# Deferred low-half splits of the left operand sums in the down-projection loop of the Vector engine, and their ordering

A Trainium2 kernel in raw Bass, reviewed for correctness before it was run.

## The reference

~~~python
import math, functools
import jax, jax.numpy as jnp
from jax import lax
import numpy as np
D_MODEL = 1024
BATCH = 1
SEQ = 1024
DEPTH = 1
DEC_BATCH = 8
DEC_SEQ = 8
PAST_LEN = 256
PAGE_SIZE = 128
D_MIX = D_MODEL
D_CONV = D_MIX // 2
CONV_W = 3
N_HEADS = 8
HEAD_DIM = (D_MIX - D_CONV) // N_HEADS
N_IDX_HEADS = 8
IDX_DIM = 64
TOPK_MAX = 256
Q_BLOCK = 128
ROPE_THETA = 10000.0
N_MEM = 256
MEM_HEADS = 4
MEM_HEAD_DIM = D_MODEL // MEM_HEADS
D_FF = 2816
EPS = 1e-6
ATTN_SCALE = HEAD_DIM ** -0.5
MEM_SCALE = MEM_HEAD_DIM ** -0.5
IDX_SCALE = (N_IDX_HEADS * IDX_DIM) ** -0.5
PROJ_SIZES = (D_CONV, D_CONV, D_CONV, N_HEADS * HEAD_DIM, N_HEADS * HEAD_DIM, N_HEADS * HEAD_DIM, N_IDX_HEADS * IDX_DIM, IDX_DIM, N_IDX_HEADS)
D_IN = 3 * D_CONV + 3 * N_HEADS * HEAD_DIM + N_IDX_HEADS * IDX_DIM + IDX_DIM + N_IDX_HEADS
kernel_name = 'hybrid_conv_dsa_memory_convffn_step'
def rms_norm(x, g):
    xf = x.astype(jnp.float32)
    y = xf * lax.rsqrt(jnp.mean(xf * xf, axis=-1, keepdims=True) + EPS)
    return (y * g.astype(jnp.float32)).astype(x.dtype)
def rope(x, pos):
    d = x.shape[-1]
    half = d // 2
    inv = jnp.exp(jnp.arange(half, dtype=jnp.float32) * (-2.0 * math.log(ROPE_THETA) / d))
    ang = pos.astype(jnp.float32)[:, None] * inv[None, :]
    shape = (ang.shape[0],) + (1,) * (x.ndim - 3) + (half,)
    cos = jnp.cos(ang).reshape(shape)
    sin = jnp.sin(ang).reshape(shape)
    xf = x.astype(jnp.float32)
    x1, x2 = xf[..., :half], xf[..., half:]
    return jnp.concatenate([x1 * cos - x2 * sin, x2 * cos + x1 * sin], axis=-1).astype(x.dtype)
def causal_dwconv3(u, prev, w):
    t = u.shape[1]
    ext = jnp.concatenate([prev.astype(u.dtype), u], axis=1)
    y = sum(ext[:, j:j + t] * w[j] for j in range(CONV_W))
    return y, ext[:, t:]
def split_projection(z, pos, q_g, k_g):
    b, t = z.shape[:2]
    cuts = np.cumsum(PROJ_SIZES)[:-1].tolist()
    cb, cc, ch, q, k, v, qi, ki, iw = jnp.split(z, cuts, axis=-1)
    q = rope(rms_norm(q.reshape(b, t, N_HEADS, HEAD_DIM), q_g), pos)
    k = rope(rms_norm(k.reshape(b, t, N_HEADS, HEAD_DIM), k_g), pos)
    v = v.reshape(b, t, N_HEADS, HEAD_DIM)
    qi = rope(qi.reshape(b, t, N_IDX_HEADS, IDX_DIM), pos)
    ki = rope(ki, pos)
    return cb, cc, ch, q, k, v, qi, ki, iw
def indexer_scores(qi, iw, ki):
    dots = jnp.einsum('bthd,bsd->bths', qi, ki, preferred_element_type=jnp.float32)
    return jnp.einsum('bths,bth->bts', jax.nn.relu(dots), iw.astype(jnp.float32)) * IDX_SCALE
def prompt_sparse_attention(q, k, v, qi, ki, iw):
    b, s = q.shape[:2]
    topk = min(TOPK_MAX, s // 4)
    key_pos = jnp.arange(s)
    gather_rows = jax.vmap(lambda rows, idx: rows[idx])
    def block(i):
        t0 = i * Q_BLOCK
        qb = lax.dynamic_slice_in_dim(q, t0, Q_BLOCK, axis=1)
        qib = lax.dynamic_slice_in_dim(qi, t0, Q_BLOCK, axis=1)
        iwb = lax.dynamic_slice_in_dim(iw, t0, Q_BLOCK, axis=1)
        q_pos = t0 + jnp.arange(Q_BLOCK)
        sc = indexer_scores(qib, iwb, ki)
        sc = jnp.where(key_pos[None, None, :] <= q_pos[None, :, None], sc, -jnp.inf)
        _, sel = lax.top_k(sc, topk)
        valid = sel <= q_pos[None, :, None]
        ks = gather_rows(k, sel)
        vs = gather_rows(v, sel)
        logits = jnp.einsum('bthd,btkhd->bthk', qb, ks, preferred_element_type=jnp.float32) * ATTN_SCALE
        p = jax.nn.softmax(jnp.where(valid[:, :, None, :], logits, -jnp.inf), axis=-1)
        o = jnp.einsum('bthk,btkhd->bthd', p.astype(vs.dtype), vs)
        return o.reshape(b, Q_BLOCK, N_HEADS * HEAD_DIM)
    out = lax.map(block, jnp.arange(s // Q_BLOCK))
    return out.transpose(1, 0, 2, 3).reshape(b, s, N_HEADS * HEAD_DIM)
def sample_sparse_attention(q, k, v, qi, ki, iw, pool_k, pool_v, pool_idx_k, page_table):
    b, t = q.shape[:2]
    past = page_table.shape[1] * PAGE_SIZE
    topk = min(TOPK_MAX, (past + t) // 4)
    ki_past = pool_idx_k[page_table].reshape(b, past, IDX_DIM).astype(ki.dtype)
    ki_all = jnp.concatenate([ki_past, ki], axis=1)
    q_pos = past + jnp.arange(t)
    key_pos = jnp.arange(past + t)
    sc = indexer_scores(qi, iw, ki_all)
    sc = jnp.where(key_pos[None, None, :] <= q_pos[None, :, None], sc, -jnp.inf)
    _, sel = lax.top_k(sc, topk)
    in_past = sel < past
    logical = jnp.minimum(sel, past - 1)
    phys = jax.vmap(lambda pt, idx: pt[idx])(page_table, logical // PAGE_SIZE)
    off = logical % PAGE_SIZE
    kp = pool_k[phys, off]
    vp = pool_v[phys, off]
    new_pos = past + jnp.arange(t)
    sel_new = jnp.any(sel[..., None] == new_pos, axis=2)
    sel_new = sel_new & (new_pos[None, None, :] <= q_pos[None, :, None])
    lp = jnp.einsum('bthd,btkhd->bthk', q, kp, preferred_element_type=jnp.float32)
    ln = jnp.einsum('bthd,bjhd->bthj', q, k, preferred_element_type=jnp.float32)
    logits = jnp.concatenate([lp, ln], axis=-1) * ATTN_SCALE
    mask = jnp.concatenate([in_past, sel_new], axis=-1)[:, :, None, :]
    p = jax.nn.softmax(jnp.where(mask, logits, -jnp.inf), axis=-1).astype(v.dtype)
    o = (jnp.einsum('bthk,btkhd->bthd', p[..., :topk], vp.astype(v.dtype))
         + jnp.einsum('bthj,bjhd->bthd', p[..., topk:], v))
    return o.reshape(b, t, N_HEADS * HEAD_DIM)
def mixer_sublayer(h, pos, conv_prev, attend, g, w_in, conv_w, q_g, k_g, w_out):
    xn = rms_norm(h, g)
    cb, cc, ch, q, k, v, qi, ki, iw = split_projection(xn @ w_in, pos, q_g, k_g)
    conv_out, conv_state = causal_dwconv3(cc * ch, conv_prev, conv_w)
    att = attend(q, k, v, qi, ki, iw)
    y = jnp.concatenate([cb * conv_out, att.astype(h.dtype)], axis=-1) @ w_out
    return h + y, conv_state, k, v, ki
def memory_kv(mem, g_src, w_kv, k_g):
    b, m, _ = mem.shape
    mk, mv = jnp.split(rms_norm(mem, g_src) @ w_kv, 2, axis=-1)
    mk = rms_norm(mk.reshape(b, m, MEM_HEADS, MEM_HEAD_DIM), k_g)
    return mk, mv.reshape(b, m, MEM_HEADS, MEM_HEAD_DIM)
def memory_sublayer(h, mk, mv, g, w_q, q_g, w_o):
    b, t, _ = h.shape
    q = rms_norm((rms_norm(h, g) @ w_q).reshape(b, t, MEM_HEADS, MEM_HEAD_DIM), q_g)
    logits = jnp.einsum('bthd,bmhd->bhtm', q, mk, preferred_element_type=jnp.float32) * MEM_SCALE
    p = jax.nn.softmax(logits, axis=-1).astype(mv.dtype)
    o = jnp.einsum('bhtm,bmhd->bthd', p, mv).reshape(b, t, MEM_HEADS * MEM_HEAD_DIM)
    return h + (o @ w_o).astype(h.dtype)
def ffn_sublayer(h, prev, g, w_gu, conv_w, conv_b, w_down):
    gate, up = jnp.split(rms_norm(h, g) @ w_gu, 2, axis=-1)
    gate_c, state = causal_dwconv3(gate, prev, conv_w)
    return h + (jax.nn.silu(gate_c + conv_b) * up) @ w_down, state
def setup_inputs(seed: int = 0) -> dict:
    key = jax.random.key(seed)
    ks = jax.random.split(key, 32)
    def nrm(i, shape, scale):
        return jax.random.normal(ks[i], shape, jnp.float32) * scale
    def gain(i, n):
        return 1.0 + 0.1 * jax.random.normal(ks[i], (DEPTH, n), jnp.float32)
    n_pages = PAST_LEN // PAGE_SIZE
    n_used = DEC_BATCH * n_pages
    n_pool = n_used + n_used // 4
    page_table = jax.random.permutation(ks[0], n_pool)[:n_used].reshape(DEC_BATCH, n_pages).astype(jnp.int32)
    return {
        'x_prompt': nrm(1, (BATCH, SEQ, D_MODEL), 1.0),
        'x_sample': nrm(2, (DEC_BATCH, DEC_SEQ, D_MODEL), 1.0),
        'cache_k': nrm(3, (DEPTH, n_pool, PAGE_SIZE, N_HEADS, HEAD_DIM), 1.0),
        'cache_v': nrm(4, (DEPTH, n_pool, PAGE_SIZE, N_HEADS, HEAD_DIM), 1.0),
        'cache_idx_k': nrm(5, (DEPTH, n_pool, PAGE_SIZE, IDX_DIM), 1.0),
        'state_conv_mix': nrm(6, (DEPTH, DEC_BATCH, CONV_W - 1, D_CONV), 1.0),
        'state_conv_ffn': nrm(7, (DEPTH, DEC_BATCH, CONV_W - 1, D_FF), 1.0),
        'cache_mem_k': nrm(8, (DEPTH, DEC_BATCH, N_MEM, MEM_HEADS, MEM_HEAD_DIM), 1.0),
        'cache_mem_v': nrm(9, (DEPTH, DEC_BATCH, N_MEM, MEM_HEADS, MEM_HEAD_DIM), 1.0),
        'page_table': page_table,
        'mem_prompt': nrm(10, (BATCH, N_MEM, D_MODEL), 1.0),
        'g_mix': gain(11, D_MODEL),
        'w_in': nrm(12, (DEPTH, D_MODEL, D_IN), D_MODEL ** -0.5),
        'conv_mix_w': nrm(13, (DEPTH, CONV_W, D_CONV), CONV_W ** -0.5),
        'q_norm_g': gain(14, HEAD_DIM),
        'k_norm_g': gain(15, HEAD_DIM),
        'w_out': nrm(16, (DEPTH, D_MIX, D_MODEL), D_MIX ** -0.5),
        'g_mem': gain(17, D_MODEL),
        'g_mem_src': gain(18, D_MODEL),
        'w_q_mem': nrm(19, (DEPTH, D_MODEL, MEM_HEADS * MEM_HEAD_DIM), D_MODEL ** -0.5),
        'w_kv_mem': nrm(20, (DEPTH, D_MODEL, 2 * MEM_HEADS * MEM_HEAD_DIM), D_MODEL ** -0.5),
        'mq_norm_g': gain(21, MEM_HEAD_DIM),
        'mk_norm_g': gain(22, MEM_HEAD_DIM),
        'w_o_mem': nrm(23, (DEPTH, MEM_HEADS * MEM_HEAD_DIM, D_MODEL), (MEM_HEADS * MEM_HEAD_DIM) ** -0.5),
        'g_ffn': gain(24, D_MODEL),
        'w_gu': nrm(25, (DEPTH, D_MODEL, 2 * D_FF), D_MODEL ** -0.5),
        'conv_ffn_w': nrm(26, (DEPTH, CONV_W, D_FF), CONV_W ** -0.5),
        'conv_ffn_b': nrm(27, (DEPTH, D_FF), 0.02),
        'w_down': nrm(28, (DEPTH, D_FF, D_MODEL), D_FF ** -0.5),
    }
def reference(x_prompt, x_sample, cache_k, cache_v, cache_idx_k, state_conv_mix, state_conv_ffn,
              cache_mem_k, cache_mem_v, page_table, mem_prompt,
              g_mix, w_in, conv_mix_w, q_norm_g, k_norm_g, w_out,
              g_mem, g_mem_src, w_q_mem, w_kv_mem, mq_norm_g, mk_norm_g, w_o_mem,
              g_ffn, w_gu, conv_ffn_w, conv_ffn_b, w_down):
    b, s, _ = x_prompt.shape
    past = page_table.shape[1] * PAGE_SIZE
    pos_p = jnp.arange(s)
    pos_s = past + jnp.arange(x_sample.shape[1])
    zero_mix = jnp.zeros((b, CONV_W - 1, D_CONV), x_prompt.dtype)
    zero_ffn = jnp.zeros((b, CONV_W - 1, D_FF), x_prompt.dtype)
    hp, hs = x_prompt, x_sample
    kp_l, vp_l, ikp_l, cmp_l, cfp_l, mkp_l, mvp_l = [], [], [], [], [], [], []
    ks_l, vs_l, iks_l, cms_l, cfs_l = [], [], [], [], []
    for l in range(DEPTH):
        hp, c_mix, k_new, v_new, ik_new = mixer_sublayer(
            hp, pos_p, zero_mix, prompt_sparse_attention,
            g_mix[l], w_in[l], conv_mix_w[l], q_norm_g[l], k_norm_g[l], w_out[l])
        mk, mv = memory_kv(mem_prompt, g_mem_src[l], w_kv_mem[l], mk_norm_g[l])
        hp = memory_sublayer(hp, mk, mv, g_mem[l], w_q_mem[l], mq_norm_g[l], w_o_mem[l])
        hp, c_ffn = ffn_sublayer(hp, zero_ffn, g_ffn[l], w_gu[l], conv_ffn_w[l], conv_ffn_b[l], w_down[l])
        kp_l.append(k_new); vp_l.append(v_new); ikp_l.append(ik_new)
        cmp_l.append(c_mix); cfp_l.append(c_ffn); mkp_l.append(mk); mvp_l.append(mv)
        attend_s = functools.partial(sample_sparse_attention, pool_k=cache_k[l], pool_v=cache_v[l],
                                     pool_idx_k=cache_idx_k[l], page_table=page_table)
        hs, c_mix_s, k_s, v_s, ik_s = mixer_sublayer(
            hs, pos_s, state_conv_mix[l], attend_s,
            g_mix[l], w_in[l], conv_mix_w[l], q_norm_g[l], k_norm_g[l], w_out[l])
        hs = memory_sublayer(hs, cache_mem_k[l], cache_mem_v[l], g_mem[l], w_q_mem[l], mq_norm_g[l], w_o_mem[l])
        hs, c_ffn_s = ffn_sublayer(hs, state_conv_ffn[l], g_ffn[l], w_gu[l], conv_ffn_w[l], conv_ffn_b[l], w_down[l])
        ks_l.append(k_s); vs_l.append(v_s); iks_l.append(ik_s); cms_l.append(c_mix_s); cfs_l.append(c_ffn_s)
    return (hp, hs,
            jnp.stack(kp_l), jnp.stack(vp_l), jnp.stack(ikp_l), jnp.stack(cmp_l), jnp.stack(cfp_l),
            jnp.stack(mkp_l), jnp.stack(mvp_l),
            jnp.stack(ks_l), jnp.stack(vs_l), jnp.stack(iks_l), jnp.stack(cms_l), jnp.stack(cfs_l))
_drawn_inputs = setup_inputs
def setup_inputs(seed=0):
    import zlib
    import numpy as np
    out = dict(_drawn_inputs(seed))
    spreads = {}
    factors = {'q_norm_g': 5.189, 'g_mem': 6.254, 'mq_norm_g': 6.235, 'conv_ffn_b': 6.641}
    for name, (base, spread) in spreads.items():
        noise = np.random.default_rng([zlib.crc32(name.encode()), seed]).standard_normal(out[name].shape)
        drawn = base * np.exp(spread * noise) if base else spread * noise
        out[name] = __import__('jax').numpy.asarray(drawn.astype(out[name].dtype))
    for name, factor in factors.items():
        out[name] = (out[name] * factor).astype(out[name].dtype)
    return out
~~~

## The kernel before

This version failed with a data race:

~~~text
RaceCondition: Single-core race (core 0)
READ(arena) without proper synchronization with prior op WRITE(arena) which is DVE instruction #1800, but this READ is only synchronized with DVE instructions through #1794.
Prior Instruction I-22199 : DVE TensorTensor wait:S[sd_sum]>=19 out=[dt.bfloat16@arena_set+70400:[[106784, 128], [1, 512]]] in=[dt.float32@arena_set+30720:[[53392, 128], [1, 512]], dt.float16@arena_set+16384:[[106784, 128], [1, 512]]] op=AluOpType.subtract  update:S[sa_tt]++1
Current Instruction I-14261 :  PE Matmult out=[dt.float32@PS_set+2048:[[4096, 128], [1, 512]]] in=[dt.float16@arena_set+76032:[[106784, 128], [1, 512]], dt.bfloat16@arena_set+70400:[[106784, 128], [1, 128]]] start_tensor_calc=False stop_tensor_calc=False tile_size=(128, 128) tile_position=(0, 0) 
~~~

Parts that the change does not touch are left out, as marked.

~~~python
from contextlib import ExitStack
import math
import numpy as np
import concourse.bass as bass
from concourse import mybir
F32 = mybir.dt.float32
F16 = mybir.dt.float16
BF16 = mybir.dt.bfloat16
I32 = mybir.dt.int32
I8 = mybir.dt.int8
ALU = mybir.AluOpType
ACT = mybir.ActivationFunctionType
AX = mybir.AxisListType
P = 128
D = 1024
KT = D // P
SEQ = 1024
DEC_B, DEC_T = 8, 8
NS = DEC_B * DEC_T
T = SEQ + NS
NT = 9
NB = SEQ // P
PAST, PAGE = 256, 128
NPG = PAST // PAGE
N_POOL = 20
H, HD = 8, 64
DA = H * HD
DC = 512
NC_T = DC // P
D_IN = 3656
TC = T // 4
MH, MD = 4, 256
NMEM = 256
DFF = 2816
FT = DFF // P
TOPK = 256
S_KEYS = PAST + DEC_T
TOPK_S = S_KEYS // 4
EPS = 1e-6
ATT_SCALE = HD ** -0.5
MEM_SCALE = MD ** -0.5
IDX_SCALE = (H * HD) ** -0.5
NEG = -3.0e38
TINY = 2.0 ** -126
MASKED = -1.0e30
GW = SEQ + 2 + DEC_B * (DEC_T + 2)
CW = GW - 2
SB0 = SEQ + 2
STR = DEC_T + 2
DIAG = NS + DEC_T
QM = 4 * (DEC_B * NS + 2 * DEC_T) + 8
RADIX = (2, 3, 4, 5, 6, 7)
RDVE, NR = 3, len(RADIX)
BITS = 32
PARTS_SAMPLE, PARTS_ATT = (1, 2), 1
QB, KB, VB, QIB, KIB = 1536, 2048, 2560, 3072, 3584
# ... lines 57 to 64 left out
def build(nc, io):
    ctx = ExitStack()
    with ctx:
# ... lines 68 to 79 left out
        on |= {"f_t": ("s4_ev", 36), "n3_chi": ("s3_relu", 48), "n3_cs": ("s2_ss", 18), "fw_sum": ("topk", 7),
               "as_sum": ("sd_mm", DEC_B), "as_hi": ("sd_sum", DEC_B), "as_lo": ("sa_tt", DEC_B),
               "ws_sum": ("sv_used", DEC_B), "ws_hi": ("v_mm", NT), "ws_lo": ("q_ht", 4), "ws_part": ("qi_ht", H + 1),
               "rs_ld0": ("selc", 48), "rs_ld1": ("sel_ld", 16), "f_c22": ("rx_cand", 33), "n3_clo": ("v_lo", 9), "f_r": ("at_max", 64), "f_part": ("at_n", NB),
# ... lines 84 to 96 left out
        def sem(name):
            name = on.get(name, (name, 0))[0]
            if name not in sems:
                sems[name] = ctx.enter_context(nc.semaphore(name))
# ... lines 101 to 103 left out
        def sb(name, shape, dt):
            return ctx.enter_context(nc.sbuf_tensor(name, shape, dt))
# ... lines 106 to 142 left out
        PS = ctx.enter_context(nc.psum_tensor("PS", [P, 8, 512], F32))
# ... lines 144 to 214 left out
        MKR = len(mkpages)
# ... lines 216 to 223 left out
        KH, HB = FT // 2, FT // 2 * 512 * 2
# ... lines 225 to 261 left out
        class Weights:
            def __init__(self, name, chunks, used, odd=99, own=None):
                self.name, self.chunks, self.used, self.odd, self.own = name, chunks, used, odd, own or {}
            def slot(self, n):
                return (n + (n >= self.odd)) % 2
# ... lines 267 to 312 left out
        A_QI, A_KI, A_V, A_CONV, A_Q, A_K = 0, 1, 2, 3, 7, 8
        A = Weights("wa", [(w_in[:, a:b], b - a) for a, b in ((QIB, QIB + 512), (KIB, D_IN), (VB, VB + 512))]
# ... lines 315 to 320 left out
        B = Weights("wb", [(w_kv[:, c * 512:c * 512 + 512], 512) for c in range(4)]
# ... lines 322 to 324 left out
        C = Weights("wc", [(w_o[:, c * 512:c * 512 + 512], 512) for c in range(2)], None)
# ... lines 326 to 395 left out
        ITEMS = [(A_QI, 0)] + [it for j in range(1, NT) for it in ((A_QI, j), (A_KI, j - 1))] + [(A_KI, NT - 1)]
        ITEMS += [(c, j) for c in (A_Q, A_K) for j in range(NT)]
        NI = len(ITEMS)
        NI1 = 2 * NT
        STORED = [k for k, (c, j) in enumerate(ITEMS) if c in (A_KI, A_K)]
        def group(L):
            return 0 if L < NI1 else 1
        TURN_LAG = 3
        def stores_of_slot(k):
            return len([m for m in STORED if m % 3 == k % 3 and m < k])
        def split_items(L):
            return len([k for k in range(L) if ITEMS[k][1] < NB or ITEMS[k][0] in (A_Q, A_K)])
        DOTS = [(i, hh) for i in range(2, NB) for hh in range(H)]
        ND = len(DOTS)
        L4 = [(f, t, g) for f in range(NC_T) for t in range(3) for g in range(3)]
        VSTEPS = NT * KT
# ... lines 412 to 415 left out
        ATT = [(i, hh) for i in reversed(range(NB)) for hh in range(H)]
        NA = len(ATT)
# ... lines 418 to 438 left out
        B_KV, B_OUT, B_Q = 0, 4, 6
        L6 = [(c, j) for c in range(2) for j in range(NT)]
        TILE_ORDER = [NB] + [4 * half + p for p in range(4) for half in range(2)]
        L8 = [(0, j) for j in range(NT)] + [(1, j) for j in TILE_ORDER]
        M3, M4, M1, M5, M7, M6, M2 = range(7)
        SUMMED = (M3, M4, M1, M7, M6)
        WSUMMED = (M1, M7, M2, M6, M5)
# ... lines 446 to 470 left out
        LOUT = [(0, j) for j in reversed(range(NT))] + [(1, j) for j in range(NT)]
        OUT_FROM, NEARLY = 36, 8
# ... lines 473 to 478 left out
        NM = Norm("nm", [P, P], lambda j: memx[:, j, :], xm_hi, xm_lo,
# ... lines 480 to 494 left out
        h3 = nc.dram_tensor("h3_scratch", [T, D], F32, kind="Internal").ap()
        FIRSTS, CONSTS = 2, 13
        P1, P5, P2, P6, P4, P7, P3 = range(7)
        LEFT = [(f11_hi, f11_lo), (x1_hi, x1_lo), (f12_hi, f12_lo), (f11_hi, f11_lo), (f22_hi, f22_lo), (x1_hi, x1_lo),
                (f11_hi, f11_lo)]
        LEFT_SUM = {P5: 0, P6: 1, P7: 2, P3: 3}
        CHAIN = (P1, P6, P7)
        BANKS = [(6, 7, 2, 3) if i in CHAIN else (4, 5, 0, 1) for i in range(7)]
        C11, C21, C12, C22 = range(4)
        ADDED = [(C11,), (C12, C22), (C11,), (C12,), (C21,), (C21, C22), (C12,)]
        SAMPLES = {P1: (0, (0, 1)), P5: (0, (1,)), P2: (KH, (0,)), P3: (KH, (1,))}
        DOWN = [(i, t) for i in range(6) for t in [0, 1, 2, 3] + [4] * (i in SAMPLES)] + [(P3, t) for t in (4, 0, 1, 2, 3)]
        def down_bank(i, t):
            return BANKS[i][t] if t < 4 else 5
        def bank_used(n):
            return max([m + 1 for m in range(n) if down_bank(*DOWN[m]) == down_bank(*DOWN[n])] or [0])
        def item_end(i):
            return max(n + 1 for n, it in enumerate(DOWN) if it[0] == i)
        W_BLOCKS = {P5: ((0, 1), (0, 0)), P2: ((1, 0),), P6: ((1, 1),), P4: ((1, 0),), P7: ((1, 1), (0, 1)), P3: ((1, 1),)}
        PIECES = [(i, k, kh, nh) for i in range(1, 7) for k in range(KH) for kh, nh in W_BLOCKS[i]]
        NPIECE = len(pieces)
# ... lines 516 to 522 left out
        STEPS = [(a, k) for a in range(4) for k in range(KH)]
        STEP_ENDS = [0, 11, 17, 22, 28, 37, 44, 44]
# ... lines 525 to 543 left out
        def _(e):
            def const(dst, src):
                e.dma_start(dst, src).then_inc(sem("const"), 16)
            def first(dst, src):
                e.dma_start(dst, src).then_inc(sem("first"), 16)
            def turns(dst, src):
                e.dma_start(dst, src.rearrange("(j p) d -> p j d", p=P)).then_inc(sem("turns_ld"), 16)
            for j in range(NT):
                e.dma_start(h[0:rows(j), j, :], dram_rows([io["x_prompt"][0], xs], j)).then_inc(sem(f"x_ld{x_group(j)}"), 16)
                if j == 0:
                    A.load(e, 0)
                    first(gb[:, :], io["g_mix"].broadcast_to([P, D]))
                    first(ident[:, :], io["c_ident"])
                if j == 3:
                    turns(cos_t[:, :, :], io["c_cos"])
# ... lines 559 to 805 left out
        def _(e):
            e.wait_ge(sem("first"), 16 * FIRSTS)
            def turn_item(L):
                c, j = ITEMS[L]
# ... lines 810 to 938 left out
            for x, item in enumerate(L4):
# ... lines 940 to 953 left out
                mm.then_inc(sem("s4_mm"), 1)
            def memory_part(it, first, end):
                c, j = it // 2, it % 2
                if first == 0:
                    if j == 0:
                        B.ready(e, B_KV + c)
                    if it >= 2:
                        e.wait_ge(sem("mkv_ev"), it - 1)
                out, wh, wl = PS[:, 6 + it % 2, :], B.high(c), B.low(c)
                for k in range(first, end):
                    e.matmul(out, xm_hi[j][:, k, :], wh[:, k, :], start=(k == 0), stop=False)
                    e.matmul(out, xm_lo[j][:, k, :], wh[:, k, :], start=False, stop=False)
# ... lines 966 to 1175 left out
            def turn_memory_keys(n):
                e.wait_ge(sem(f"mkb_ld{n % MKR}"), upto(f"mkb_ld{n % MKR}", 16 * (n // MKR + 1)))
                j = n // 4 - 2
                if n == DEC_B or 2 <= n < DEC_B or n >= DEC_B and n % 2 == 0:
                    e.wait_ge(sem("mkb_lo"), upto("mkb_lo", n if n == DEC_B else n - 1))
                elif n > DEC_B and n % 4 == 1 and j >= 3:
# ... lines 1182 to 1351 left out
            def product(f, i, halves):
                for q in range(4):
                    k = slice(q * P, (q + 1) * P)
                    for w, s in ((fw_hi, s_hi), (fw_hi, s_lo), (fw_lo, s_hi)):
                        first, last = q == 0 and w is fw_hi and s is s_hi, q == 3 and w is fw_lo
                        for c in halves:
                            mm = e.matmul(PS[:, product_bank(f, i) + c, 0:TC], w[:, i, k], s[i][:, q, c, :],
                                          start=first, stop=last)
                return mm
            e.wait_ge(sem("l8_ev"), upto("l8_ev", len(L8) - 1))
# ... lines 1362 to 1388 left out
            def left_ready(i, k):
# ... lines 1390 to 1394 left out
                if i in LEFT_SUM:
                    e.wait_ge(sem("as_lo"), upto("as_lo", KH * LEFT_SUM[i] + k + 1))
            def right_ready(i, k):
                if i == P1 and k == 0:
# ... lines 1399 to 1401 left out
                if i != P1:
                    e.wait_ge(sem("ws_lo"), upto("ws_lo", right(i, k)))
            def down_tile(i, t, first):
                (xh, xl), wh, wl, cols = LEFT[i], z_hi[i % 2], z_lo[i % 2], slice(t * P, (t + 1) * P)
                out = PS[:, down_bank(i, t), :]
                for k in range(KH):
                    if first:
                        left_ready(i, k)
                        right_ready(i, k)
# ... lines 1411 to 1415 left out
                mm.then_inc(sem("sw_mm"), 1)
            def down_samples(i, first):
                k0, wh, wl = SAMPLES[i][0], z_hi[i % 2], z_lo[i % 2]
                for k in range(KH):
                    if first:
                        right_ready(i, k)
                    for x, w in ((fs_hi, wh), (fs_lo, wh), (fs_hi, wl)):
# ... lines 1423 to 1426 left out
                mm.then_inc(sem("sw_mm"), 1)
            def turn_ffn_states(first, end):
                for f in range(first, end):
                    t = e.transpose(PS[0:18, BANKS[P5][(f - first) // 4], (f % 4) * P:(f % 4 + 1) * P], g_state[:, f, :],
                                    ident[:, :])
                t.then_inc(sem("ffnst_tp"), 1)
# ... lines 1433 to 1455 left out
        def _(e):
# ... lines 1457 to 1762 left out
            def sample_scores_out(hh):
                e.wait_ge(sem("ms_qk"), hh + 1)
                copy(ms_rows[:, :], PS[:, 7, 0:2 * NS], "ms_raw")
            def value_pages(first):
                for n in range(first, first + 4):
                    e.wait_ge(sem(f"mvb_ld{n % 4}"), upto(f"mvb_ld{n % 4}", 16 * (n // 4 + 1)))
                    if n >= DEC_B:
# ... lines 1770 to 1840 left out
            def norm_root(n):
# ... lines 1842 to 1848 left out
                e.activation(stat[0:r, 16 + n:17 + n], stat[0:r, n:n + 1], ACT.Sqrt, bias=eps[0:r, :],
                             scale=1.0 / D).then_inc(sem("n3_rt"), 1)
            def token_hi(g, first, end):
                for n in range(first, end):
                    e.wait_ge(sem("n3_cs"), upto("n3_cs", 5 * g + n + 1))
                    copy(in_sum(s_hi[SUMMED[n]], g), as_sum(combo(n, g), g), "n3_chi")
# ... lines 1855 to 1948 left out
            for w in range(6):
                for k in range(KH):
# ... lines 1951 to 1967 left out
                    if w == 1 and k == 3:
                        e.wait_ge(sem("st_out"), 64)
                        residual_block(C12)
                        residual_block(C22)
                    first, steps = STEP_ENDS[w], STEP_ENDS[w + 1] - STEP_ENDS[w]
                    for n in range(first + steps * k // KH, first + steps * (k + 1) // KH):
                        left_hi(n)
                    right_hi(w + 1, k)
# ... lines 1976 to 1979 left out
        def _(e):
# ... lines 1981 to 1983 left out
            e.memset(eps[:, :], EPS).then_inc(sem("eps"), 1)
            e.wait_ge(sem("first"), 16 * FIRSTS)
            def head_norm(L, n, v, heads, width, gain, tmp, s_ss, s_rt, last):
                vh = v.rearrange("p (a d) -> p a d", d=width)
# ... lines 1988 to 2233 left out
            for L in range(NI1, NI + TURN_LAG):
# ... lines 2235 to 2240 left out
                if L < NI:
                    item_norm(L)
                    if L == NI - 1:
                        e.wait_ge(sem("s2_mm"), NI)
                        e.memset(qm_all[:, :], 0.0).then_inc(sem("qm_zero"), 1)
                    if (L - NI1) % 2 == 0 and NI1 < L < NI - 2 or L == NI - 1:
                        update()
                if L in (NI1 + 6, NI1 + 7):
# ... lines 2249 to 2434 left out
                    memory_keys_lo(keys + 2)
                if j >= 2:
                    q = j - 2
                    e.wait_ge(sem("ma_hi"), upto("ma_hi", q + 1))
                    e.tensor_tensor(xb_lo[:, :, tcols(q)], PS[:, 4:6, :].rearrange("p a (c q) -> p (a c) q", q=P),
                                    xb_hi[:, :, tcols(q)], ALU.subtract).then_inc(sem("ma_lo"), 1)
                if j < NB - 2:
                    memory_keys_lo(keys + 3)
                if j < NB and j % 2 == 0:
                    e.wait_ge(sem("ms_pte"), hh + 1)
                    e.tensor_tensor(sp_lo[:, :], PS[:, 7, 384:384 + 2 * NS], sp_hi[:, :], ALU.subtract
                                    ).then_inc(sem("ms_plo"), 1)
            def output_sum(L):
                c, j = L8[L]
                e.wait_ge(sem("l8_mm"), upto("l8_mm", L + 1))
                v = h[0:rows(j), j, c * 512:(c + 1) * 512]
                for out, cs in tile_parts(j, L % 4):
                    x = e.tensor_tensor(v[:, cs], out, v[:, cs], ALU.add)
                x.then_inc(sem("l8_ev"), 1)
            def token_sum(g, first, end):
                b11, b12, b21, b22 = turned(g)
                s22, s11 = single(0, g), single(1, g)
                how = ((b12, s22, ALU.subtract), (b21, s11, ALU.subtract), (b11, s22, ALU.add), (b21, s22, ALU.add),
                       (b12, s11, ALU.add))
                for n in range(first, end):
                    if n == 0:
                        e.wait_ge(sem("n3_hi"), upto("n3_hi", 4 * g + 2))
                        if g >= 1:
                            e.wait_ge(sem("n3_clo"), upto("n3_clo", 5 * g))
                    x, y, op = how[n]
                    e.tensor_tensor(combo(n, g), x, y, op).then_inc(sem("n3_cs"), 1)
            def token_lo(g):
                for n, i in enumerate((M5, M2)):
                    e.wait_ge(sem("n3_hi"), upto("n3_hi", 4 * g + 2 + n + 1))
                    e.tensor_tensor(in_sum(s_lo[i], g), as_sum(single(n, g), g), in_sum(s_hi[i], g), ALU.subtract
                                    ).then_inc(sem("n3_lo"), 1)
            def weight_sums(f):
                a11, a12, a21, a22 = (weight_quarter(g, half) for g in range(2) for half in range(2))
                for g in range(2):
                    e.wait_ge(sem(f"fw_ld{g}"), upto(f"fw_ld{g}", 16 * (f + 1)))
                p11, p22 = a11, a22
                if f >= 1:
                    e.wait_ge(sem("fw_ps"), upto("fw_ps", 2 * f))
                    e.wait_ge(sem("fw_lo"), 7 * f)
                    p11, p22 = PS[:, 6, :], PS[:, 7, :]
                for out, x, y, op in ((w_sums[1], a11, p22, ALU.add), (w_sums[7], a12, p22, ALU.subtract),
                                      (w_sums[2], a21, p22, ALU.add), (w_sums[6], a21, p11, ALU.subtract)):
                    e.tensor_tensor(out, x, y, op).then_inc(sem("fw_sum"), 1)
                e.wait_ge(sem("fw_sum"), upto("fw_sum", 5 * f + 4))
                e.tensor_tensor(a12, a12, p11, ALU.add).then_inc(sem("fw_sum"), 1)
            def norm(n):
                if n >= 2:
                    e.wait_ge(sem("n3_tp"), upto("n3_tp", n - 1))
                N3.dve_norm(e, n, lambda n: xnorm[0:N3.tiles[n], n % 2, :])
            for L in range(NT):
                output_sum(L)
            e.wait_ge(sem("g_ld"), 48)
            output_sum(NT)
            norm(0)
            for g in range(4):
                output_sum(NT + 2 * g + 1)
                token_sum(g, 0, 3)
                norm(2 * g + 1)
                output_sum(NT + 2 * g + 2)
                token_sum(g, 3, 5)
                norm(2 * g + 2)
                token_lo(g)
                if g == 0:
                    weight_sums(0)
            token_sum(4, 0, 5)
            token_lo(4)
            for f in range(FT):
                if f + 1 < FT:
                    weight_sums(f + 1)
                m1, m5, m7, m6, m2 = (product_psum(f, i) for i in (M1, M5, M7, M6, M2))
                e.wait_ge(sem("gu_mm"), 7 * f + M1 + 1)
                e.wait_ge(sem("f_t"), upto("f_t", 2 * f + 2))
                if f >= 1:
                    e.wait_ge(sem("f_mul"), f)
                e.tensor_tensor(up[:, 2:4, :], m1, t3, ALU.add)
                e.tensor_tensor(up[:, 0:2, :], m1, t4, ALU.add).then_inc(sem("f_part"), 1)
                if f == FT - 1:
                    down_lo(e, 0, "dw_lo_first")
                e.wait_ge(sem("f_part"), upto("f_part", 2 * f + 1))
                def gate_part(th, m, t):
                    e.tensor_tensor(gate_s[:, 2 + 512 * th:2 + 512 * th + 512].rearrange("p (a b) -> p a b", a=2),
                                    m[:, :, 0:256], t[:, :, 0:256], ALU.add)
                    return e.tensor_tensor(gs[:, 4 * th:4 * th + 4, 2:STR].rearrange("p (a b) c -> p a b c", a=2),
                                           m[:, :, 256:TC].rearrange("p a (b c) -> p a b c", c=DEC_T),
                                           t[:, :, 256:TC].rearrange("p a (b c) -> p a b c", c=DEC_T), ALU.add)
                e.wait_ge(sem("gu_mm"), 7 * f + M5 + 1)
                if f >= 1:
                    e.wait_ge(sem("f_st"), f)
                gate_part(1, m5, t3)
                e.tensor_tensor(up[:, 0:2, :], up[:, 0:2, :], m5, ALU.subtract).then_inc(sem("f_part"), 1)
                e.wait_ge(sem("f_part"), upto("f_part", 2 * f + 2))
                e.wait_ge(sem("gu_mm"), 7 * f + M7 + 1)
                gate_part(0, m7, up[:, 0:2, :]).then_inc(sem("f_gate"), 1)
                e.wait_ge(sem("f_gate"), f + 1)
                e.wait_ge(sem("f_pre"), f + 1)
                if f >= 1:
                    e.wait_ge(sem("f_lo"), f)
                cv = conv_s[:, 0:CW]
                link(e.tensor_scalar(cv, gate_s[:, 0:CW], ffn_sw[:, f, 16:17], None, ALU.mult))
                link(e.scalar_tensor_tensor(cv, gate_s[:, 1:1 + CW], ffn_sw[:, f, 17:18], cv, ALU.mult, ALU.add))
                e.scalar_tensor_tensor(cv, gate_s[:, 2:2 + CW], ffn_sw[:, f, 18:19], cv, ALU.mult, ALU.add
                                       ).then_inc(sem("f_conv"), 1)
                e.wait_ge(sem("gu_mm"), 7 * f + M6 + 1)
                e.tensor_tensor(up[:, 2:4, :], m6, up[:, 2:4, :], ALU.add).then_inc(sem("f_r"), 1)
                e.wait_ge(sem("f_r"), upto("f_r", f + 1))
                e.wait_ge(sem("gu_mm"), 7 * f + M2 + 1)
                e.tensor_tensor(up[:, 0:2, :], m2, t4, ALU.add)
                e.tensor_tensor(up[:, 2:4, :], up[:, 2:4, :], m2, ALU.subtract).then_inc(sem("f_c22"), 1)
                e.wait_ge(sem("f_c22"), upto("f_c22", f + 1))
                e.wait_ge(sem("f_silu"), f + 1)
                v = conv_s[:, 0:SEQ].rearrange("p (a b) -> p a b", a=4)
                e.tensor_tensor(v, up[:, :, 0:256], v, ALU.mult)
                v = conv_own.rearrange("p (a b) c -> p a b c", a=4)
                e.tensor_tensor(v, up[:, :, 256:TC].rearrange("p a (b c) -> p a b c", c=DEC_T), v, ALU.mult
                                ).then_inc(sem("f_mul"), 1)
            e.wait_ge(sem("f_hi"), FT)
            for x, hi, t in ((f12_lo, f12_hi, 0), (f22_lo, f22_hi, 512)):
                e.tensor_tensor(x[:, KH - 1, :], conv_s[:, t:t + 512], hi[:, KH - 1, :], ALU.subtract)
            e.tensor_tensor(fs_lo[:, FT - 1, :].rearrange("p (b c) -> p b c", c=DEC_T), conv_own,
                            fs_hi[:, FT - 1, :].rearrange("p (b c) -> p b c", c=DEC_T), ALU.subtract
                            ).then_inc(sem("f_lo_last"), 1)
            def left_sum(n):
                a, k = STEPS[n]
                s = f21[:, k, :]
                if n == 0:
                    e.wait_ge(sem("f_lo"), FT - 1)
                    e.wait_ge(sem("f_lo_last"), upto("f_lo_last", 1))
                if a == 0:
                    link(e.tensor_tensor(s, s, f22_hi[:, k, :], ALU.add))
                    e.tensor_tensor(s, s, f22_lo[:, k, :], ALU.add).then_inc(sem("as_sum"), 1)
                if a == 1:
                    link(e.tensor_tensor(s, s, f11_hi[:, k, :], ALU.subtract))
                    e.tensor_tensor(s, s, f11_lo[:, k, :], ALU.subtract).then_inc(sem("as_sum"), 1)
                if a == 2:
                    t = s3_part[:, k % 2, :]
                    link(e.tensor_tensor(t, f22_hi[:, k, :], s, ALU.subtract))
                    e.tensor_tensor(t, t, f22_lo[:, k, :], ALU.add).then_inc(sem("as_sum"), 1)
                if a == 3:
                    link(e.tensor_tensor(s, f12_hi[:, k, :], s, ALU.subtract))
                    e.tensor_tensor(s, s, f12_lo[:, k, :], ALU.add).then_inc(sem("as_sum"), 1)
            def left_lo(n):
                a, k = STEPS[n]
                hi, lo = (f11_hi, f11_lo) if a % 2 else (x1_hi, x1_lo)
                e.wait_ge(sem("as_hi"), upto("as_hi", n + 1))
                e.tensor_tensor(lo[:, k, :], s3_part[:, k % 2, :] if a == 2 else f21[:, k, :], hi[:, k, :], ALU.subtract
                                ).then_inc(sem("as_lo"), 1)
            def right_part(i, k):
                piece_loaded(e, i, k)
                e.wait_ge(sem("ws_lo"), upto("ws_lo", right((P5, P6)[i == P4], k)))
                e.tensor_tensor(piece(i, k), piece(i, k), z_hi[1][:, k, :], ALU.subtract).then_inc(sem("ws_part"), 1)
            def down_sum(i, t):
                n = DOWN.index((i, t))
                e.wait_ge(sem("sw_mm"), n + 1)
                e.wait_ge(sem("rs_ld0"), upto("rs_ld0", 16 * 6))
                if i >= P5:
                    e.wait_ge(sem("rs_ld1"), upto("rs_ld1", 32))
                if t < 4:
                    for c in ADDED[i]:
                        x = e.tensor_tensor(c_sum[:, c, t, :], PS[:, down_bank(i, t), :], c_sum[:, c, t, :], ALU.add)
                else:
                    for c in SAMPLES[i][1]:
                        x = e.tensor_tensor(cs_sum[:, c, :], PS[:, down_bank(i, t), 0:256], cs_sum[:, c, :], ALU.add)
                x.then_inc(sem("sw_ev"), 1)
            for w in range(6):
                first, steps = STEP_ENDS[w], STEP_ENDS[w + 1] - STEP_ENDS[w]
                for k in range(KH):
                    if w + 1 in (P6, P4):
                        right_part(w + 1, k)
                    for n in range(first + steps * k // KH, first + steps * (k + 1) // KH):
                        left_sum(n)
                        if n >= 1:
                            left_lo(n - 1)
                    if k in (4, 7, 9):
                        down_sum(w, (4, 7, 9).index(k))
                if w in (0, 2, 4, 5):
                    left_lo(STEP_ENDS[w + 1] - 1)
                down_sum(w, 3)
                if w in SAMPLES:
                    down_sum(w, 4)
            for t in (4, 0, 1, 2, 3):
                down_sum(P3, t)
        @block.gpsimd
        def _(e):
            A.split_lo(e, A_QI)
            A.split_lo(e, A_KI)
            for half in range(2):
                e.wait_ge(sem("wa_hi"), 2 * A_V + half + 1)
                for k in range(4):
                    e.wait_ge(sem("s2_roped"), 7 + 4 * half + k)
                    x = e.tensor_tensor(A.low(A_V)[:, 4 * half + k, :], wst[half][:, k, :],
                                        A.high(A_V)[:, 4 * half + k, :], ALU.subtract)
                x.then_inc(sem("wa_lo"), 1)
            def by_head(out, src, name):
                for hh in range(H):
                    r = slice((hh % 2) * HD, (hh % 2 + 1) * HD)
                    e.tensor_copy(out(hh)[r, :, hh * DEC_T:(hh + 1) * DEC_T],
                                  src[r, hh // 2, :].rearrange("p (b c) -> p b c", c=DEC_T)
                                  ).then_inc(sem(name), 1)
            e.wait_ge(sem("s2_te"), NI1)
            e.memset(qi_ht[:, :, :], 0.0).then_inc(sem("qi_ht"), 1)
            e.wait_ge(sem("qi_ht"), 1)
            by_head(lambda hh: qi_ht, qiT_s, "qi_ht")
            e.wait_ge(sem("qi_ht"), H + 1)
            cnt = [0]
            def link(ins):
                chain(e, ins, "pool", cnt)
            def spaced(v):
                return v[:, SB0:SB0 + DEC_B * STR].rearrange("p (b c) -> p b c", c=STR)[:, :, 0:DEC_T]
            us = u_s[:, SB0:SB0 + DEC_B * STR].rearrange("p (b c) -> p b c", c=STR)
            def sample(v):
                return v[:, SEQ:T].rearrange("p (b c) -> p b c", c=DEC_T)
            last_of = {f: max(x for x, it in enumerate(L4) if it[0] == f) for f in range(NC_T)}
            for j in range(NT):
                n = rows(j)
                e.wait_ge(sem("v_ev"), j + 1)
                e.tensor_tensor(v_lo[0:n, j, :], v_f32[0:n, j % 2, :], v_hi[0:n, j, :], ALU.subtract
                                ).then_inc(sem("v_lo"), 1)
                if j in (3, 5):
                    A.split_lo(e, A_CONV, [int(j == 5)])
            for f in range(NC_T):
                A.split_lo(e, A_CONV + f + 1)
                e.wait_ge(sem("s4_ev"), last_of[f] + 1)
                if f == 0:
                    e.memset(u_s[:, 0:2], 0.0)
                e.tensor_copy(us[:, :, 0:2], mix_sw[:, f, 0:16].rearrange("p (b c) -> p b c", c=2))
                e.tensor_tensor(u_s[:, 2:2 + SEQ], cc_s[:, 0:SEQ], ch_s[:, 0:SEQ], ALU.mult)
                link(e.tensor_tensor(us[:, :, 2:STR], sample(cc_s), sample(ch_s), ALU.mult))
                e.tensor_copy(u_state[:, f, 0:16].rearrange("p (b c) -> p b c", c=2), us[:, :, DEC_T:STR])
                e.tensor_copy(u_state[:, f, 16:18], u_s[:, SEQ:SEQ + 2]).then_inc(sem("conv_u"), 1)
                e.wait_ge(sem("conv_t"), 3 * (f + 1))
                link(e.tensor_tensor(cc_s[:, 0:CW], cc_s[:, 0:CW], ch_s[:, 0:CW], ALU.add))
                link(e.tensor_tensor(cc_s[:, 0:CW], cc_s[:, 0:CW], tap2[:, 0:CW], ALU.add))
                e.tensor_tensor(ch_s[:, 0:SEQ], cc_s[:, 0:SEQ], cb_s[:, 0:SEQ], ALU.mult)
                e.tensor_tensor(sample(ch_s), spaced(cc_s), sample(cb_s), ALU.mult).then_inc(sem("conv_y"), 1)
                e.wait_ge(sem("conv_hi"), f + 1)
                e.tensor_tensor(ct_lo[:, f, :], ch_s[:, 0:T], ct_hi[:, f, :], ALU.subtract).then_inc(sem("conv_lo"), 1)
            e.wait_ge(sem("conv_lo"), NC_T)
            for L in range(NI1, NI):
                c, j = ITEMS[L]
                n = rows(j)
                if L in (NI1 + 4, NI1 + 6):
                    A.split_lo(e, A_K, [int(L == NI1 + 6)])
                if L in (NI1 + NT + 3, NI1 + NT + 5):
                    B.split_lo(e, 0, [int(L == NI1 + NT + 5)])
                e.wait_ge(sem("s2_n"), L - NI1 + 1)
                pair = raws[1][0:n, L % 3, :].rearrange("p (a two d) -> p a two d", two=2, d=32)
                r = raws[1][0:n, L % 3, :].rearrange("p (a d) -> p a d", d=32)
                t1 = rope1s[1][0:n, :].rearrange("p (a two d) -> p a two d", two=2, d=32)
                t2 = rope2s[1][0:n, :].rearrange("p (a two d) -> p a two d", two=2, d=32)
                cs = cos_t[0:n, j, :][:, None, :].broadcast_to([n, 2 * H, 32])
                sn = sin_t[0:n, j, :][:, None, :].broadcast_to([n, H, 32])
                e.tensor_tensor(rope1s[1][0:n, :].rearrange("p (a d) -> p a d", d=32), r, cs, ALU.mult)
                e.tensor_tensor(t2[:, :, 0, :], pair[:, :, 1, :], sn, ALU.mult)
                link(e.tensor_tensor(t2[:, :, 1, :], pair[:, :, 0, :], sn, ALU.mult))
                if L >= 3:
                    e.wait_ge(sem("s2_tp"), L - 2)
                if stores_of_slot(L):
                    e.wait_ge(sem(f"s2_st{L % 3}"), 16 * stores_of_slot(L))
                out = ropeds[1][0:n, L % 3, :].rearrange("p (a two d) -> p a two d", two=2, d=32)
                e.tensor_tensor(out[:, :, 0, :], t1[:, :, 0, :], t2[:, :, 0, :], ALU.subtract)
                e.tensor_tensor(out[:, :, 1, :], t1[:, :, 1, :], t2[:, :, 1, :], ALU.add
                                ).then_inc(sem("s2_roped"), 1)
                e.wait_ge(sem("s2_roped"), L + 1)
            def masked_blocks(v, odd):
                r = v[odd * HD:(odd + 1) * HD, odd * DEC_T:odd * DEC_T + 4 * (DEC_B * NS + 16)]
                return r.rearrange("p (a x) -> p a x", a=4)[:, :, 0:DEC_B * NS].rearrange(
                    "p a (b c) -> p a b c", c=NS)[:, :, :, 0:DEC_T]
            e.wait_ge(sem("qm_zero"), upto("qm_zero", 1))
            e.wait_ge(sem("s2_lo"), split_items(NI1 + NT))
            for odd in range(2):
                for out, src in ((qm_hi, qs_hi), (qm_lo, qs_lo)):
                    e.tensor_copy(masked_blocks(out, odd), src[odd * HD:(odd + 1) * HD, :, :].rearrange(
                        "p a (b c) -> p a b c", c=DEC_T)).then_inc(sem("q_ht"), 1)
            e.wait_ge(sem("q_ht"), 4)
            B.split_lo(e, 1)
            for b in range(DEC_B):
                for pg in range(NPG):
                    e.wait_ge(sem("sv_hi"), upto("sv_hi", 2 * b + pg + 1))
                    e.tensor_tensor(vs_lo[:, b % 2, pg, :], vpage[:, pg, :], vs_hi[:, b % 2, pg, :], ALU.subtract
                                    ).then_inc(sem("sv_lo"), 1)
                if b in (2, 4):
                    B.split_lo(e, b // 2 + 1)
            for n in range(4, 6):
                B.split_lo(e, n)
            e.wait_ge(sem("at_pv"), NA)
            e.wait_ge(sem("at_ulo"), len(UNITS))
            for j in range(1, NT):
                e.wait_ge(sem("l6_ev"), NT - j)
                e.tensor_copy(h[0:rows(j), j, 0:512], xparts[j][0:rows(j), :]).then_inc(sem("h_moved"), 1)
            for j in range(2):
                e.wait_ge(sem("mv_hi"), upto("mv_hi", j + 1))
                e.tensor_tensor(mv_lo[:, j, :], mv0[:, j, :], mv_hi[:, j, :], ALU.subtract).then_inc(sem("mem_moved"), 1)
            for n in range(6, 8):
                B.split_lo(e, n)
            for n in range(MH * DEC_B):
                e.wait_ge(sem("mvs_hi"), upto("mvs_hi", n + 1))
                e.tensor_tensor(svp_lo[n % DEC_B], mvpage[:, n % 4, :, :], svp_hi[n % DEC_B], ALU.subtract
                                ).then_inc(sem("mvs_lo"), 1)
            for n in range(2):
                C.split_lo(e, n)
            def weight_lo(f, i):
                if f >= FT:
                    return
                e.wait_ge(sem("fw_hi"), 7 * f + i + 1)
                e.tensor_tensor(fw_lo[:, i, :], w_src[i], fw_hi[:, i, :], ALU.subtract).then_inc(sem("fw_lo"), 1)
            def sums_lo(g):
                for n, i in enumerate(SUMMED):
                    e.wait_ge(sem("n3_chi"), upto("n3_chi", 5 * g + n + 1))
                    e.tensor_tensor(in_sum(s_lo[i], g), as_sum(combo(n, g), g), in_sum(s_hi[i], g), ALU.subtract
                                    ).then_inc(sem("n3_clo"), 1)
            def ffn_low(f):
# ... lines 2751 to 2807 left out
INPUTS = ["x_prompt", "x_sample", "cache_k", "cache_v", "cache_idx_k", "state_conv_mix", "state_conv_ffn",
# ... lines 2809 to 2811 left out
OUTPUTS = [("o_yp", (1, SEQ, D)), ("o_ys", (DEC_B, DEC_T, D)), ("o_kp", (1, 1, SEQ, H, HD)),
# ... lines 2813 to 2816 left out
def constants():
    pos = np.concatenate([np.arange(SEQ), np.tile(PAST + np.arange(DEC_T), P // DEC_T)]).astype(np.float32)
# ... lines 2819 to 2836 left out
def kernel(**inputs):
# ... lines 2838 to 2842 left out
    io = {name: nc.dram_tensor(name, a.shape, mybir.dt.from_np(a.dtype), kind="ExternalInput").ap()
          for name, a in arrays.items()}
    for name, shape in OUTPUTS:
        io[name] = nc.dram_tensor(name, shape, F32, kind="ExternalOutput").ap()
# ... lines 2847 to 2850 left out
~~~

## The change

The seven-product down projection builds its left sums on the Vector engine. Scalar rounds each sum to a high half, and Vector then subtracts to get the low half one step late, so that it does not stall on Scalar. The change sets at which steps the late `left_lo` is issued across the six windows, so that it fits with the ones flushed at a window's end. It also orders the reuse of the two-slot `s3_part` buffer behind the split that reads the same slot.

~~~diff
--- before.py
+++ after.py
@@ -2571,8 +2571,9 @@
                     link(e.tensor_tensor(s, s, f11_hi[:, k, :], ALU.subtract))
                     e.tensor_tensor(s, s, f11_lo[:, k, :], ALU.subtract).then_inc(sem("as_sum"), 1)
                 if a == 2:
                     t = s3_part[:, k % 2, :]
+                    e.wait_ge(sem("as_lo"), upto("as_lo", n - 1))
                     link(e.tensor_tensor(t, f22_hi[:, k, :], s, ALU.subtract))
                     e.tensor_tensor(t, t, f22_lo[:, k, :], ALU.add).then_inc(sem("as_sum"), 1)
                 if a == 3:
                     link(e.tensor_tensor(s, f12_hi[:, k, :], s, ALU.subtract))
@@ -2606,9 +2607,9 @@
                     if w + 1 in (P6, P4):
                         right_part(w + 1, k)
                     for n in range(first + steps * k // KH, first + steps * (k + 1) // KH):
                         left_sum(n)
-                        if n >= 1:
+                        if n > first or w in (2, 4):
                             left_lo(n - 1)
                     if k in (4, 7, 9):
                         down_sum(w, (4, 7, 9).index(k))
                 if w in (0, 2, 4, 5):
~~~

## The check

The check is the build for the chip, then a run in the instruction-level simulator with its race detector on. The run must end, and the outputs must be finite and agree with the reference within bounds. The ways it can end:

A. it passes
B. a data race: two accesses to the same memory (SBUF, PSUM or DRAM) that nothing orders, a PSUM bank conflict among them
C. a semaphore race: a wait that different increments can meet, or an increment or clear that is not ordered with a wait and can change what the wait sees
D. deadlock or hang: instructions wait on each other for ever, whether the build finds the cycle, the simulator stops, or the run times out
E. NaN or inf turns up in an output or on the way
F. wrong values: finite, but they differ from the reference by more than the check allows
G. a read of memory that was never written or still holds another tile's data, or an access out of bounds
H. the build refuses the kernel: no space, an operand or instruction that the hardware rules do not allow, or a check of the builder such as low-precision accumulation
I. the chip stops the program with an error

## The review, before the run

**Emission of `left_lo`, the riskiest part.** `STEP_ENDS = [0, 11, 17, 22, 28, 37, 44, 44]` and `KH` is 11. The rule is `if n > first or w in (2, 4)`, plus the flush `if w in (0, 2, 4, 5)`.
- w=0 (n 0..10): the loop emits 0..9 and the flush emits 10.
- w=1 (11..16): the loop emits 11..15, with no flush.
- w=2 (17..21): the loop emits 16..20 and the flush emits 21.
- w=3 (22..27): the loop emits 22..26, with no flush.
- w=4 (28..36): the loop emits 27..35 and the flush emits 36.
- w=5 (37..43): the loop emits 37..42 and the flush emits 43.

Each of the 44 steps is emitted once, in order, so `as_lo` value n+1 means that step n has landed. The old rule emitted 10, 21 and 36 twice. The reported race is the second `left_lo(10)`: its wait is `sd_sum>=19`, which is base 8 plus 11. That write is gone.

**PE side.** `left_ready` waits for `KH * LEFT_SUM[i] + k + 1`.
- P5 needs 1..11, issued by the end of w=0, before `down_sum(0, 3)`.
- P6 needs 12..22, issued by the end of w=2.
- P7 needs 23..33, issued by the end of w=4.
- P3 needs 34..44, issued by the end of w=5.

Every value is issued before Vector waits on `sw_mm` for the item that needs it, so no cycle arises here.

**`s3_part`.** Step n (a=2, n 22..32) writes slot `k % 2`. The last reader of that slot on Vector is `left_lo(n-2)`, issued immediately before `left_sum(n)`. The link inside `left_sum(n-1)` precedes that read and does not cover it. `upto("as_lo", n - 1)` is exactly the completion of step n-2.

The awaited increment always comes earlier in the same queue. At n=22, step 20 is issued. At n=28, step 26 is issued (w=3, after `left_sum(27)`). At n=29, step 27 is issued after `left_sum(28)`. The wait cannot block on itself. Scalar's read of the slot for step n-2 is covered because `left_lo(n-2)` waited for `as_hi` n-1.

**`f21`.** `left_sum(n)` rewrites `f21[:, k]` in a=1 and a=3. In a=1 the readers are step n-11's `left_hi` and `left_lo`. In a=3 the readers are step n-22's `left_hi` and `left_lo`, and `left_sum(n-11)`. All lie many links back. A deferred `left_lo(n-1)` touches a different k from `left_sum(n)`, also at the 10/11, 21/22 and 32/33 seams.

**`x1_lo` and `f11_lo` overwrites.** `left_lo` waits for `as_hi`, which follows `as_sum`, so Vector's own read of `f11_lo` in a=1 is finished. PE's earlier reads are ordered on Vector by its `down_sum` waits on `sw_mm`; those of the matching high half must be ordered by `left_hi`, which overwrites it. Its body is not shown. The timing suits it: a=1 starts in w=1 after P1, a=2 in w=3 after P5, and a=3 in w=4 after P6.

**Deadlock.** The carried splits 16 and 27 wait for Scalar's `left_hi` from the previous window at k=10. Scalar's visible order does not depend on `as_lo`. `right_part` precedes `left_sum` in both old and new code.

**Semaphore sharing.** `as_lo` sits on `sa_tt` with base 8. All 44 later increments come from Vector in order, and all new thresholds exceed the base.

**Numerics, shapes and banks.** These are unchanged. The removed instructions were repeats, and `down_sum`, `ADDED` and the PSUM banks are untouched.

**Least trusted.** The unseen `left_hi` and the aliasing of `s3_part`, in windows 1 to 5. The previous run stopped in P5, so it says little about them. Nothing in the change moves those accesses earlier.

Chances: A 82%, B 10%, C 1%, D 3%, E 0.5%, F 2%, G 1%, H 0.3%, I 0.2%.

Forecast: A.

## The result

The version passed the check. It also gave the right result on a Trainium2 chip.

## Why

The earlier run decides what the old fault was. The racing write waits for `S[sd_sum]>=19`. `as_hi` sits on `sd_sum` with a base of `DEC_B`, so 19 is 8 + 11, the wait of `left_lo(10)`.

The instruction numbers fit the second issue of it. Take #1794 as the flush of step 10 at the end of window 0. Then `down_sum(0, 3)` is one add (#1795), and `down_sum(0, 4)` is two (#1796, #1797). `left_sum(11)` is two more (#1798, #1799). The old `if n >= 1:` then issues `left_lo(10)` again as #1800. Matmults of P5 had already been released to read `x1_lo`.

**Each split once.** The new rule is `if n > first or w in (2, 4):`, and the flush is `if w in (0, 2, 4, 5):`. The loop and flush together emit 0..10, 11..15, 16..21, 22..26, 27..36 and 37..43. That is 44 splits, each once and in order. A window carries the previous step exactly when the window before it did not flush.

The old rule also repeated 21 and 36. Each repeat would have put `as_lo` one further ahead of the step it stands for, so PE waits after the first could have passed early. The old run stopped before that could show.

**PE's reads.** `left_ready` waits for `upto("as_lo", KH * LEFT_SUM[i] + k + 1)`. With no repeats, value n + 1 means that step n has landed. P5 needs up to 11, P6 up to 22, P7 up to 33 and P3 up to 44. All are issued by the end of windows 0, 2, 4 and 5, before Vector needs a result of those items.

**The two slots of `s3_part`.** Steps 22..32 write slot `k % 2`. From step 24 on, the split that last read the slot is step n - 2. The issue order is `left_sum(n-1)`, `left_lo(n-2)`, `left_sum(n)`. The link inside `left_sum(n-1)` comes before that read and cannot cover it. The new `e.wait_ge(sem("as_lo"), upto("as_lo", n - 1))` covers it exactly. It covers Scalar's read as well, because `left_lo(n-2)` itself waited for `as_hi` at n - 1.

The wait always refers to an increment earlier in Vector's own queue. At n = 28 it asks for step 26, issued in window 3 after `left_sum(27)`. At n = 29 it asks for step 27, carried into window 4 after `left_sum(28)`.

**What would have broken it (not run).** Without `or w in (2, 4)`, step 16 would never be issued. Before `left_sum(23)` only 21 splits would stand in the queue: 0..15 and 17..21. That call waits for 22, and the next split, `left_lo(22)`, stands behind it in the same queue. Vector would wait for itself. A wait of `n` in place of `n - 1` would also hang it at step 23, since `left_lo(22)` is issued only after `left_sum(23)`.

**Numbers.** The repeated splits recomputed the same subtraction, and dropping them changes no low half that is stored. The sums, banks and `ADDED` are untouched.

**Not settled.** No run has the repeat removed but the `s3_part` wait left out, so it is not shown that the detector would have reported that slot. The old run stopped in an earlier window. The order between PE's earlier reads of `x1_hi` and `f11_hi` and their later overwrite rests on `left_hi`. The body of `left_hi` is not printed.

## On a chip

A simulator pass means that the race detector reported no unordered accesses, PSUM bank conflicts among them, but it does not by itself show that no engines meet in one PSUM bank and quadrant on silicon, which the Trainium skill's "PSUM — Partial Sum Buffer" says ends with an error status and mostly wrong data. Here a Trainium2 run gave the right result, which supports the pass but does not prove every interleaving.

## The review in hindsight

The review was right, and the step that decided it was the window-by-window list ending "Each of the 44 steps is emitted once, in order, so `as_lo` value n+1 means that step n has landed." It tied the reported write to the second `left_lo(10)` through base 8 plus 11, and the gap from #1794 to #1800 bears this out. It then checked that the new wait refers only to increments earlier in Vector's queue, which ruled out Vector waiting on itself there.

One statement is slightly too broad: "The last reader of that slot on Vector is `left_lo(n-2)`". For n = 22 and 23 the splits of steps 20 and 21 read `f21`, not `s3_part`. For those two steps the wait guards no earlier `s3_part` split. This does not change the result.

It named `left_hi` as unseen and kept 10% on a data race, which is fair for lines not printed.

## What to carry to other kernels

When work is deferred by one step across windows, list for each window which steps the loop emits and which the flush emits, and check that every step appears exactly once. A repeat can rewrite data that a consumer was already released to read, and it puts the counting semaphore ahead of the step it stands for. For a two-slot buffer, find the last reader of the slot on each engine and check that a wait before the rewrite covers every one of them. Where the awaited increment comes from the waiting engine's own queue, check that it stands earlier there than the wait.
